# A change to a kernel

A Trainium2 kernel in Tile. Each change is traced through the code before it is run; then its result is given, and at the end why.

## The inputs

From the reference program:

~~~python
D_MODEL = 1024
BATCH = 1
SEQ = 1024
DEPTH = 1
CHUNK = 64
MEM_LEN = 256
MIX_WIDTH = D_MODEL
CONV_WIDTH = MIX_WIDTH // 2
CONV_K = 31
RWKV_WIDTH = MIX_WIDTH - CONV_WIDTH
RWKV_HEAD = 64
RWKV_HEADS = RWKV_WIDTH // RWKV_HEAD
DECAY_LORA = 32
AAA_LORA = 32
GATE_LORA = 96
N_XHEADS = 4
XHEAD_DIM = D_MODEL // N_XHEADS
D_FF = 4 * D_MODEL
RMS_EPS = 1e-6
LN_EPS = 1e-5
GN_EPS = 1e-5 * RWKV_HEAD
RWKV_COLS = 3 * RWKV_WIDTH + DECAY_LORA + AAA_LORA + GATE_LORA
IN_COLS = 2 * CONV_WIDTH + RWKV_COLS
kernel_name = 'hybrid_conformer_rwkv7_stream_block'
_drawn_inputs = setup_inputs
def setup_inputs(seed: int = 0) -> dict:
    key = jax.random.key(seed)
    ks = jax.random.split(key, 32)
    L, D = DEPTH, D_MODEL
    f32 = jnp.float32
    def nrm(k, shape, scale):
        return jax.random.normal(k, shape, f32) * scale
    def gain(k, shape):
        return 1.0 + 0.02 * jax.random.normal(k, shape, f32)
    return {
        'x': jax.random.normal(ks[0], (BATCH, SEQ, D), f32),
        'mem': jax.random.normal(ks[1], (BATCH, MEM_LEN, D), f32),
        'g_mix': gain(ks[2], (L, D)),
        'w_in': nrm(ks[3], (L, D, IN_COLS), D ** -0.5),
        'conv_w': nrm(ks[4], (L, CONV_K, CONV_WIDTH), CONV_K ** -0.5),
        'conv_b': nrm(ks[5], (L, CONV_WIDTH), 0.02),
        'conv_ln_g': gain(ks[6], (L, CONV_WIDTH)),
        'conv_ln_b': nrm(ks[7], (L, CONV_WIDTH), 0.02),
        'mu_b': jax.random.uniform(ks[8], (L, RWKV_COLS), f32, 0.0, 1.0),
        'w0': jax.random.uniform(ks[9], (L, RWKV_WIDTH), f32, -6.0, 1.0),
        'w_decay2': nrm(ks[10], (L, DECAY_LORA, RWKV_WIDTH), 0.1 * DECAY_LORA ** -0.5),
        'a0': nrm(ks[11], (L, RWKV_WIDTH), 0.1),
        'a_lora2': nrm(ks[12], (L, AAA_LORA, RWKV_WIDTH), 0.5 * AAA_LORA ** -0.5),
        'g_lora2': nrm(ks[13], (L, GATE_LORA, RWKV_WIDTH), GATE_LORA ** -0.5),
        'k_k': 0.85 + nrm(ks[14], (L, RWKV_WIDTH), 0.02),
        'k_a': 1.0 + nrm(ks[15], (L, RWKV_WIDTH), 0.02),
        'r_k': nrm(ks[16], (L, RWKV_WIDTH), 0.1),
        'lnx_g': gain(ks[17], (L, RWKV_WIDTH)),
        'lnx_b': nrm(ks[18], (L, RWKV_WIDTH), 0.02),
        'w_out': nrm(ks[19], (L, MIX_WIDTH, D), MIX_WIDTH ** -0.5),
        'g_cross': gain(ks[20], (L, D)),
        'g_mem': gain(ks[21], (L, D)),
        'wq': nrm(ks[22], (L, D, D), D ** -0.5),
        'wk': nrm(ks[23], (L, D, D), D ** -0.5),
        'wv': nrm(ks[24], (L, D, D), D ** -0.5),
        'wo': nrm(ks[25], (L, D, D), D ** -0.5),
        'g_ffn': gain(ks[26], (L, D)),
        'w_ff1': nrm(ks[27], (L, D, D_FF), D ** -0.5),
        'w_ff2': nrm(ks[28], (L, D_FF, D), D_FF ** -0.5),
        'g_final': gain(ks[29], (D,)),
    }
def setup_inputs(seed=0):
    import zlib
    import numpy as np
    out = dict(_drawn_inputs(seed))
    spreads = {}
    factors = {'g_mix': 3.513,
     'conv_b': 16.524,
     'conv_ln_g': 42.191,
     'conv_ln_b': 42.24,
     'w_decay2': 8.0,
     'a0': 3.976,
     'k_k': 64.0,
     'k_a': 8.0,
     'lnx_g': 56.778,
     'lnx_b': 51.689,
     'g_cross': 8.0,
     'g_mem': 8.0,
     'g_ffn': 17.845,
     'g_final': 8.579}
    for name, (base, spread) in spreads.items():
        noise = np.random.default_rng([zlib.crc32(name.encode()), seed]).standard_normal(out[name].shape)
        drawn = base * np.exp(spread * noise) if base else spread * noise
        out[name] = __import__('jax').numpy.asarray(drawn.astype(out[name].dtype))
    for name, factor in factors.items():
        out[name] = (out[name] * factor).astype(out[name].dtype)
    return out
~~~

## The kernel

This version passes the check below. Parts that the changes do not touch are left out, as marked.

~~~python
import math
from contextlib import ExitStack
import concourse.bass as bass
import concourse.tile as tile
from concourse import mybir
from concourse.masks import make_identity
F32 = mybir.dt.float32
F32R = mybir.dt.float32r
AF = mybir.ActivationFunctionType
ALU = mybir.AluOpType
AX = mybir.AxisListType
PSUM = bass.MemoryType.PSUM
DRAM = bass.MemoryType.DRAM
P = 128
S = 1024
D = 1024
KC = D // P
HALF = 512
M = 256
FF = 4096
TAPS = 31
HEADS = 8
N = 64
C = 64
TAPA, TAPB = 5, 4
FS = 0
F0, F1 = (2, 1, 1), (3, 3, 4)
DECAY = math.exp(-0.5)
RMS_EPS = 1e-6
LN_EPS = 1e-5
GN_EPS = 1e-5 * N
def f32(ap):
    return ap.bitcast(F32)
class Trunk:
    def __init__(self, tc, a, out, dbg=None):
        self.tc, self.nc, self.a, self.out, self.dbg = tc, tc.nc, a, out, dbg or {}
    def pool(self, name, bufs=1, **kw):
        return self.tc.tile_pool(name=name, bufs=bufs, **kw)
    def bank(self, pool, tag, bufs=None):
        kw = {} if bufs is None else {"bufs": bufs}
        return pool.tile([P, 512], F32, tag=tag, name=tag, **kw)
    def split(self, hi, lo, src):
        nc = self.nc
        nc.scalar.copy(hi, src)
        nc.vector.tensor_tensor(lo, src, f32(hi), ALU.subtract)
    def mm3(self, ps, lhs, rhs, first=True, last=True):
        nc = self.nc
        n = len(lhs)
        for k in range(n):
            (lh, ll), (rh, rl) = lhs[k], rhs[k]
            nc.tensor.matmul(ps, lh, rh, start=first and k == 0, stop=False)
            nc.tensor.matmul(ps, lh, rl, start=False, stop=False)
            nc.tensor.matmul(ps, ll, rh, start=False, stop=last and k == n - 1)
    def rstd(self, pool, var, n, shape, tag, eps, floor=None):
        nc = self.nc
        t = pool.tile(shape, F32, tag=tag + "v", name=tag + "v")
        if floor is None:
            nc.vector.tensor_scalar(t, var, 1.0 / n, eps, ALU.mult, ALU.add)
        else:
            nc.vector.tensor_scalar(t, var, floor, None, ALU.max)
        r = pool.tile(shape, F32, tag=tag + "r", name=tag + "r")
        p, w = shape[0], shape[1]
        nc.gpsimd.tensor_tensor(r, t, self.mhalf[:p, :w], ALU.pow)
        return r
    def identity(self, pc):
        nc = self.nc
        self.ident = pc.tile([P, P], F32, name="ident")
        make_identity(nc, self.ident)
        self.mhalf = pc.tile([P, 16], F32, name="mhalf")
        nc.vector.memset(self.mhalf, -0.5)
    def constants(self, pc, tmp):
# ... lines 72 to 77 left out
        prow = tmp.tile([P, P], F32, name="prow")
        nc.vector.memset(prow, 0.0)
        self.pi = {}
        at = 0
# ... lines 82 to 96 left out
        crow = tmp.tile([TAPS * 4, P], F32, name="crow")
        nc.sync.dma_start(crow, a["conv_w"][0].rearrange("t (c p) -> (t c) p", p=P))
        pp = self.bank(ps, "mm")
        nc.tensor.transpose(pp[:, 0:P], prow, self.ident)
        nc.tensor.transpose(pp[:, P : P + TAPS * 4], crow, self.ident[: TAPS * 4, : TAPS * 4])
        self.pcol = pc.tile([P, nrow], F32, name="pcol")
        nc.vector.tensor_copy(self.pcol, pp[:, 0:nrow])
        self.cw = pc.tile([P, TAPS * 4], F32, name="cw")
        nc.vector.tensor_copy(self.cw, pp[:, P : P + TAPS * 4])
        j = self.pi["mu"]
        self.omm = pc.tile([P, 14], F32, name="omm")
        nc.vector.tensor_scalar(self.omm, self.pcol[:, j : j + 14], -1.0, 1.0, ALU.mult, ALU.add)
        j = self.pi["k_a"]
        self.kam = pc.tile([P, 4], F32, name="kam")
        nc.vector.tensor_scalar(self.kam, self.pcol[:, j : j + 4], -1.0, 1.0, ALU.mult, ALU.add)
    def col(self, name, j=0, p=P):
        i = self.pi[name] + j
        return self.pcol[:p, i : i + 1]
    def mixer_constants(self, pb, tmp):
        nc, a = self.nc, self.a
        bones = tmp.tile([P, P], F32, name="bones")
# ... lines 118 to 120 left out
        self.cent = pb.tile([P, P], F32, name="cent")
        nc.vector.scalar_tensor_tensor(self.cent, bones, -1.0 / N, self.ident, ALU.mult, ALU.add)
        self.bones_r = pb.tile([P, 4, P], F32, name="bones_r")
        self.bones_k = pb.tile([P, 4, HEADS], F32, name="bones_k")
# ... lines 125 to 131 left out
        self.spread = pb.tile([HEADS, 4, P], F32, name="spread")
        nc.sync.dma_start(
            self.spread, a["k_k"][0:1, :].rearrange("o (p f) -> o p f", f=P).broadcast_to([HEADS, 4, P])
        )
        nc.gpsimd.affine_select(
            self.spread, self.spread, pattern=[[P, 4], [1, P]], compare_op=ALU.is_ge, fill=0.0,
            base=0, channel_multiplier=-N,
        )
        nc.gpsimd.affine_select(
            self.spread, self.spread, pattern=[[-P, 4], [-1, P]], compare_op=ALU.is_ge, fill=0.0,
            base=N - 1, channel_multiplier=N,
        )
        self.mask = pb.tile([P, P], F32, name="mask")
        nc.gpsimd.memset(self.mask, 1.0)
        for lo in (0, 64):
            m = self.mask[lo : lo + 64]
            nc.gpsimd.affine_select(
                m[:, 0:64], m[:, 0:64], pattern=[[1, 64]], compare_op=ALU.is_gt, fill=0.0,
                base=0, channel_multiplier=-1,
            )
            nc.gpsimd.affine_select(
                m[:, 64:128], m[:, 64:128], pattern=[[1, 64]], compare_op=ALU.is_ge, fill=0.0,
                base=0, channel_multiplier=-1,
            )
        self.reset = pb.tile([P, 8, C], F32, name="reset")
        nc.gpsimd.memset(self.reset, 1.0)
        nc.gpsimd.memset(self.reset[:, :, 0:1], 0.0)
    def lora_weights(self, pool):
        nc, a = self.nc, self.a
        self.gl2 = pool.tile([96, 512], F32, name="gl2")
        nc.sync.dma_start(self.gl2, a["g_lora2"][0])
        self.lw = {}
        for name, bias in (("w_decay2", "w0"), ("a_lora2", "a0")):
            st = pool.tile([97, 512], F32, tag="lst", name="lst")
            for i in range(3):
                nc.sync.dma_start(st[32 * i : 32 * i + 32, :], a[name][0])
            nc.sync.dma_start(st[96:97, :], a[bias][0:1, :])
            w = pool.tile([98, 512], F32R, name="l_" + name)
            nc.scalar.copy(w[0:97], st)
            nc.vector.tensor_tensor(w[64:96], st[64:96], f32(w[64:96]), ALU.subtract)
            lo = pool.tile([97, 512], F32R, tag="llo", name="llo")
            nc.vector.tensor_tensor(lo[96:97], st[96:97], f32(w[96:97]), ALU.subtract)
            nc.sync.dma_start(f32(w[97:98]), f32(lo[96:97]))
            self.lw[name] = w
    def gain(self, pool, name):
        g = pool.tile([P, D], F32, tag="g", name="g", bufs=1)
        src = self.a[name] if name == "g_final" else self.a[name][0]
        self.nc.sync.dma_start(g, src.rearrange("(o d) -> o d", o=1).broadcast_to([P, D]))
        return g
    def rms_scale(self, pool, src):
        nc = self.nc
        junk = pool.tile([P, D], F32, tag="xs", name="junk", bufs=2)
        ssq = pool.tile([P, 1], F32, tag="ssq", name="ssq", bufs=2)
        nc.scalar.activation(junk, src, AF.Square, accum_out=ssq)
        return junk, self.rstd(pool, ssq, D, [P, 1], "rs", RMS_EPS)
    def norm_T(self, pool, src, g, hi, lo, tag="mm"):
        self.features(self.norm(pool, src, g), hi, lo, tag)
    def norm(self, pool, src, g):
        t, r = self.rms_scale(pool, src)
        self.nc.vector.scalar_tensor_tensor(t, src, r, g, ALU.mult, ALU.mult)
        return t
    def features(self, t, hi, lo, tag="mm"):
        nc = self.nc
        for k in range(0, KC, 4):
            pp = self.bank(self.ps, tag, None if tag == "mm" else 2)
            for i in range(4):
                nc.tensor.transpose(pp[:, i * P : (i + 1) * P], t[:, (k + i) * P : (k + i + 1) * P], self.ident)
            self.split(hi[:, k : k + 4], lo[:, k : k + 4], pp.rearrange("p (k t) -> p k t", t=P))
    def weight(self, ring, src, shape, own=""):
        nc = self.nc
        st = ring.tile(shape, F32, tag="wst", name="wst")
        nc.sync.dma_start(st, src)
        hi = ring.tile(shape, F32R, tag=f"whi{own}", name="whi")
        lo = ring.tile(shape, F32R, tag=f"wlo{own}", name="wlo")
        nc.scalar.copy(hi, st)
        nc.gpsimd.tensor_tensor(lo, st, f32(hi), ALU.subtract)
        return hi, lo
    def cols(self, name, c0, m):
        return self.a[name][0, :, c0 : c0 + m].rearrange("(k p) n -> p k n", p=P)
    def run(self):
        tc, nc, a = self.tc, self.nc, self.a
        ctx = ExitStack()
        left, right = [], []
        def push(stack, name, bufs=1):
            cm = self.pool(name, bufs=bufs, side="right" if stack is right else None, reuse_waits="tile")
            stack.append(cm)
            return cm.__enter__()
        def pop(stack, n=1):
            for _ in range(n):
                stack.pop().__exit__(None, None, None)
        with ctx:
            dr = ctx.enter_context(self.pool("dram", space=DRAM))
            self.dz = dr.tile([6, 4, P, S], F32, name="dz")
            self.dg = dr.tile([KC, P, 4 * M], F32, name="dg")
            self.dv = dr.tile([4, 2, P, D], F32, name="dv")
            self.drp = dr
            self.dc = dr.tile([4, P, S], F32, name="dc")
            self.du = dr.tile([4, P, S], F32, name="du")
            psA = self.pool("psA", bufs=8, space=PSUM, reuse_waits="tile")
            self.ps = psA.__enter__()
            pc = push(left, "pc")
            pb = push(left, "pb")
            self.py = push(right, "py")
            pV = push(right, "pV", 2)
            ph = push(right, "ph1")
            hT = [None, self.norm_half_tiles(ph, "hT1")]
            pW = push(right, "pW", 2)
            pz = push(right, "pz")
            ph = push(right, "ph0")
            hT[0] = self.norm_half_tiles(ph, "hT0")
            pl = push(right, "pl")
            self.pm = push(left, "pMem")
            px = push(left, "px")
            self.prev = pb.tile([P, 14], F32, name="prev")
            self.taps = self.tap_steps(pV)
            self.mixer_in(pc, pb, px, pl, pW, pz, hT)
            pop(right, 2)
            pop(left)
            psA.__exit__(None, None, None)
            psB = self.pool("psB", bufs=2, space=PSUM, reuse_waits="tile")
            self.ps = psB.__enter__()
            pB = push(left, "pB")
            self.rwkv_begin(pB)
            self.side = self.pair_steps(pW, pz, hT, 1)
            self.ym = [self.py_tile(F32).rearrange("p (k t) -> p k t", t=P) for i in range(8)]
            self.fills = F0
# ... lines 258 to 269 left out
            x1 = [px1.tile([P, D], F32, name=f"x1_{i}") for i in range(8)]
            at = []
            def side():
                pw, w = push(right, "pW0"), [None, None]
                norms = self.conv_norms(pw, x1)
                for k, _ in enumerate(self.memory_side(push(right, "pM"), pw, w)):
                    if k % 3 == 2:
                        next(norms, None)
                    yield
                for _ in norms:
                    yield
                pop(right)
                yield from self.mix_steps(pw, push(right, "pX"), x1, w, at)
# ... lines 283 to 301 left out
            h1 = [[ph1.tile([P, KC, P], F32R, name=f"h1{e}{i}") for e in "hl"] for i in range(8)]
# ... lines 303 to 305 left out
            pT = push(left, "pT")
            def swap():
                pop(right)
                return self.norm_tiles(push(right, "phf"), "hf")
            hf, feed = self.attention(pT, pG, pn, h1, x1, G0, swap)
            pop(left, 2)
            pF = push(left, "pF")
            self.ffn(pF, pn, hf, x1, feed)
            pop(left, 3)
            pop(right, 3)
            psC.__exit__(None, None, None)
    def py_tile(self, dt):
        return self.py.tile([P, HALF], dt, tag="y", name="y", bufs=8)
    def norm_tiles(self, pool, name):
        t = [[pool.tile([P, KC, HALF], F32R, name=f"{name}{i}{h}") for h in range(2)] for i in ("hi", "lo")]
        return list(zip(*t))
    def norm_half_tiles(self, pool, name):
        return [pool.tile([P, KC, HALF], F32R, name=name + i) for i in ("hi", "lo")]
    def at(self, priority, fn):
        tc = self.tc
        was = tc.cur_priority
        tc.cur_priority = priority
        fn()
        tc.cur_priority = was
    def memory_in(self, px):
        nc = self.nc
        self.memT = [self.pm.tile([P, 4, M], F32, tag="ms", name="memT", bufs=2) for _ in range(2)]
        ts = []
        for i in range(2):
            t = px.tile([P, D], F32, tag="x", name="mem", bufs=4)
            nc.sync.dma_start(t, self.a["mem"][0, i * P : (i + 1) * P, :])
            _, r = self.rms_scale(px, t)
            nc.vector.tensor_scalar(t, t, r, None, ALU.mult)
            ts.append(t)
        for k in range(KC):
            pp = self.bank(self.ps, "mm")
            for i in range(2):
                nc.tensor.transpose(pp[:, i * P : (i + 1) * P], ts[i][:, k * P : (k + 1) * P], self.ident)
            nc.scalar.activation(self.memT[k // 4][:, k % 4, :], pp[:, :M], AF.Identity, scale=self.col("g_mem", k))
    def memory_side(self, pM, pw, wo):
        nc, a, ps = self.nc, self.a, self.ps
        mem = self.memT
        def m4(shape, name):
            return pM.tile(shape, F32, tag="m4", name=name, bufs=4)
        def keys(name, out):
            for g in range(4):
                pp = self.bank(ps, "mm")
                for e in range(2):
                    w = m4([P, KC, P], "wkv")
                    nc.sync.dma_start(w, self.cols(name, (2 * g + e) * P, P))
                    for k in range(KC):
                        nc.tensor.matmul(
                            pp[:, e * M : (e + 1) * M], w[:, k, :], mem[k // 4][:, k % 4, :], start=k == 0, stop=k == KC - 1
                        )
                nc.scalar.copy(out[:, 2 * g : 2 * g + 2, :], pp.rearrange("p (e m) -> p e m", m=M))
                yield
        kT = pM.tile([P, KC, M], F32, tag="kv", name="kT")
        yield from keys("wk", kT)
        for d in range(KC):
            st = m4([P, D], "wq")
            nc.sync.dma_start(st, a["wq"][0, d * P : (d + 1) * P, :])
            wT = m4([P, KC, P], "wqT")
            for g in range(2):
                pp = self.bank(ps, "mm")
                for f in range(4):
                    c = 4 * g + f
                    nc.tensor.transpose(pp[:, f * P : (f + 1) * P], st[:, c * P : (c + 1) * P], self.ident)
                nc.scalar.copy(wT[:, 4 * g : 4 * g + 4, :], pp.rearrange("p (f d) -> p f d", d=P))
                yield
            gs = m4([P, 4, M], "gs")
            for g in range(2):
                pp = self.bank(ps, "mm")
                for e in range(2):
                    f0 = 2 * (2 * g + e)
                    for f in (f0, f0 + 1):
                        nc.tensor.matmul(
                            pp[:, e * M : (e + 1) * M], wT[:, f, :], kT[:, f, :], start=f == f0, stop=f != f0
                        )
                nc.scalar.copy(gs[:, 2 * g : 2 * g + 2, :], pp.rearrange("p (e m) -> p e m", m=M))
                yield
            nc.sync.dma_start(self.dg[d], gs.rearrange("p h m -> p (h m)"))
        vT = pM.tile([P, KC, M], F32, tag="kv", name="vT")
        yield from keys("wv", vT)
        for h in range(4):
            if h == 2:
                wo[0] = self.out_weights(pw, lambda: m4([P, D], "wst")[:, 0:512], 0, 0)
            w = []
            for i in range(2):
                t = m4([P, D], "wo")
                nc.sync.dma_start(t, a["wo"][0, (2 * h + i) * P : (2 * h + i + 1) * P, :])
                w.append(t)
            for m in range(2):
                vs = m4([P, D], "vs")
                for n in range(2):
                    pp = self.bank(ps, "mm")
                    cs = slice(n * 512, n * 512 + 512)
                    for i in range(2):
                        nc.tensor.matmul(
                            pp, vT[:, 2 * h + i, m * P : (m + 1) * P], w[i][:, cs], start=i == 0, stop=i == 1
                        )
                    nc.scalar.copy(vs[:, cs], pp)
                    yield
                nc.sync.dma_start(self.dv[h, m], vs)
    def project(self, w, hT, h, m):
        wh, wl = w
        pp = self.bank(self.ps, "mm")
        hi, lo = hT[h]
        self.mm3(
            pp[:m, :],
            [(wh[:, k, :], wl[:, k, :]) for k in range(KC)],
            [(hi[:, k, :], lo[:, k, :]) for k in range(KC)],
        )
        return pp[:m, :]
    def shift_mix(self, dst, pp, j, h, m):
        nc = self.nc
        i = self.pi["mu"] + j
        mu = self.pcol[:m, i : i + 1]
        nc.scalar.activation(dst, pp, AF.Identity, scale=self.omm[:m, j : j + 1])
        nc.vector.scalar_tensor_tensor(
            dst[:, 1:HALF], pp[:, 0 : HALF - 1], mu, dst[:, 1:HALF], ALU.mult, ALU.add
        )
        if h == 0:
            nc.scalar.copy(self.prev[:m, j : j + 1], pp[:, HALF - 1 : HALF])
        else:
            nc.vector.scalar_tensor_tensor(
                dst[:, 0:1], self.prev[:m, j : j + 1], mu, dst[:, 0:1], ALU.mult, ALU.add
            )
    def mixer_in(self, pc, pb, px, pl, pW, pz, hT):
        nc, a = self.nc, self.a
        def load(i):
            t = px.tile([P, D], F32, tag="x", name="xt", bufs=4)
            nc.sync.dma_start(t, a["x"][0, i * P : (i + 1) * P, :])
            return t
        xs = [load(0)]
        g = self.gain(px, "g_mix")
        xs += [load(i) for i in range(1, 4)]
        def norm(i):
            return self.norm(px, xs[i] if i < 4 else load(i), g)
        def features(t, i):
            ts_ = slice((i % 4) * P, (i % 4) * P + P)
            self.features(t, *(z[:, :, ts_] for z in hT[i // 4]))
        def conv(c, h, wg, wv):
            pg = self.project(wg, hT, h, P)
            sg = pz.tile([P, HALF], F32, tag="z", name="sg", bufs=4)
            nc.scalar.activation(sg, pg, AF.Sigmoid)
            pv = self.project(wv, hT, h, P)
            nc.vector.tensor_tensor(sg, pv, sg, ALU.mult)
            nc.sync.dma_start(self.du[c, :, h * HALF : (h + 1) * HALF], sg)
        def conv_weights(c):
            return [self.weight(pW, self.cols("w_in", o + c * P, P), [P, KC, P]) for o in (512, 0)]
        self.identity(pc)
        t = norm(0)
        w = conv_weights(0)
        for i in range(4):
            features(t, i)
            if i < 3:
                t = norm(i + 1)
        self.constants(pc, px)
        ts = [norm(4), norm(5)]
        conv(0, 0, *w)
        self.mixer_constants(pb, px)
        features(ts.pop(0), 4)
        ts.append(norm(6))
        features(ts.pop(0), 5)
        ts.append(norm(7))
        self.lora_weights(pl)
        lora = [self.weight(pl, self.cols("w_in", o, n), [P, KC, n], e) for e, (o, n) in enumerate(((2560, 64), (2624, 96)))]
        zl = [self.lora_in(pl, lora, hT, 0)]
        features(ts.pop(0), 6)
        features(ts.pop(0), 7)
        zl[0] += (self.lora_gate(pl, lora, hT, 0),)
        conv(0, 1, *w)
        zl.append(self.lora_in(pl, lora, hT, 1) + (self.lora_gate(pl, lora, hT, 1),))
        for c in range(1, 4):
            w = conv_weights(c)
            for h in range(2):
                conv(c, h, *w)
                self.tap(2 * TAPA)
                if c == 1:
                    self.lora_out(pz, h, *zl[h])
            if c == 3:
                self.memory_in(px)
        for _ in self.pair_steps(pW, pz, hT, 0):
            self.tap(TAPA)
    def tap(self, n):
        for _ in range(n):
            next(self.taps, None)
    def tap_steps(self, pV):
        nc = self.nc
        for c in range(4):
            for h in range(2):
                t0 = h * HALF
                u = pV.tile([P, TAPS - 1 + HALF], F32, tag="u", name="u")
                if h == 0:
                    nc.gpsimd.memset(u[:, 0 : TAPS - 1], 0.0)
                    nc.sync.dma_start(u[:, TAPS - 1 :], self.du[c, :, 0:HALF])
                else:
                    nc.sync.dma_start(u, self.du[c, :, t0 - TAPS + 1 : t0 + HALF])
                acc = pV.tile([P, HALF], F32, tag="acc", name="acc")
                nc.vector.tensor_scalar(
                    acc, u[:, 0:HALF], self.cw[:, c : c + 1], self.col("conv_b", c), ALU.mult, ALU.add
                )
                yield
                for t in range(1, TAPS):
                    nc.vector.scalar_tensor_tensor(
                        acc, u[:, t : t + HALF], self.cw[:, t * 4 + c : t * 4 + c + 1], acc, ALU.mult, ALU.add
                    )
                    if t < TAPS - 1:
                        yield
                nc.sync.dma_start(self.dc[c, :, t0 : t0 + HALF], acc)
                yield
    def lora_in(self, pl, w, hT, h):
        nc = self.nc
        z = pl.tile([64, HALF], F32, tag="zl", name="zl")
        self.shift_mix(z, self.project(w[0], hT, h, 64), 12, h, 64)
        zw = pl.tile([98, HALF], F32R, tag="zw", name="zw", bufs=2)
        za = pl.tile([98, HALF], F32R, tag="za", name="za", bufs=2)
        for t in (zw, za):
            nc.gpsimd.memset(f32(t[96:98]), 1.0)
        nc.scalar.activation(z[0:32], z[0:32], AF.Tanh)
        nc.scalar.copy(zw[0:32], z[0:32])
        nc.scalar.copy(zw[64:96], z[0:32])
        nc.vector.tensor_tensor(zw[32:64], z[0:32], f32(zw[0:32]), ALU.subtract)
        nc.scalar.copy(za[32:64], z[32:64])
        nc.scalar.copy(za[64:96], z[32:64])
        nc.vector.tensor_tensor(za[0:32], z[32:64], f32(za[32:64]), ALU.subtract)
        return zw, za
    def lora_gate(self, pl, w, hT, h):
        zg = pl.tile([96, HALF], F32, tag="zg", name="zg", bufs=2)
        self.shift_mix(zg, self.project(w[1], hT, h, 96), 13, h, 96)
        self.nc.scalar.activation(zg, zg, AF.Sigmoid)
        return zg
    def lora_out(self, pz, h, zw, za, zg):
        nc = self.nc
        for i, t, w in ((3, zw, self.lw["w_decay2"]), (4, za, self.lw["a_lora2"]), (5, zg, self.gl2)):
            for p in range(4):
                pp = self.bank(self.ps, "mm")
                nc.tensor.matmul(pp, w[:, p * P : (p + 1) * P], t, start=True, stop=True)
                sg = pz.tile([P, HALF], F32, tag="z", name="sg", bufs=4)
                if i == 5:
                    nc.scalar.copy(sg, pp)
                else:
                    nc.scalar.activation(sg, pp, AF.Sigmoid)
                nc.sync.dma_start(self.dz[i, p, :, h * HALF : (h + 1) * HALF], sg)
    def pair_steps(self, pW, pz, hT, h):
        nc = self.nc
        for p in range(4):
            for i in range(3):
                j = 4 * i + p
                w = self.weight(pW, self.cols("w_in", 1024 + j * P, P), [P, KC, P])
                z = pz.tile([P, HALF], F32, tag="z", name="z", bufs=4)
                self.shift_mix(z, self.project(w, hT, h, P), j, h, P)
                nc.sync.dma_start(self.dz[i, p, :, h * HALF : (h + 1) * HALF], z)
                yield
    def conv_norms(self, pool, x1):
        nc, ps = self.nc, self.ps
        for i in range(8):
            y, st = (x1[i][:, n * HALF : n * HALF + HALF].rearrange("p (c t) -> p c t", t=P) for n in range(2))
            nc.sync.dma_start(st, self.dc[:, :, i * P : (i + 1) * P].rearrange("c p t -> p c t"))
            pp = self.bank(ps, "mm")
            for c in range(4):
                nc.tensor.transpose(pp[:, c * P : (c + 1) * P], st[:, c, :], self.ident)
            bst = pool.tile([P, 6], F32, tag="bst", name="bst")
            nc.vector.bn_stats(bst, pp)
            mv = pool.tile([P, 2], F32, tag="bmv", name="bmv")
            nc.vector.bn_aggr(mv, bst)
            r = self.rstd(pool, mv[:, 1:2], 1, [P, 1], "cn", LN_EPS)
            st = x1[i][:, HALF:]
            nc.vector.tensor_scalar(st, pp, mv[:, 0:1], r, ALU.subtract, ALU.mult)
            yield
            pp = self.bank(ps, "mm")
            for c in range(4):
                nc.tensor.transpose(pp[:, c * P : (c + 1) * P], st[:, c * P : (c + 1) * P], self.ident)
            for c in range(4):
                nc.scalar.activation(
                    y[:, c, :], pp[:, c * P : (c + 1) * P], AF.Identity, bias=self.col("conv_ln_b", c),
                    scale=self.col("conv_ln_g", c),
                )
            yield
            if i % 4 == 3:
                for j in range(i - 3, i + 1):
                    nc.scalar.activation(x1[j][:, 0:HALF], x1[j][:, 0:HALF], AF.Silu)
    BUFS = dict(AR=2, BK=2, zv=2, T=2, Z=2, WC=3, UV=4, BT=2, Yt=2)
    def tb(self, pool, shape, tag, name=None, dt=F32):
        return pool.tile(shape, dt, tag=tag, name=name or tag, bufs=self.BUFS.get(tag, 1))
    def rwkv_begin(self, pB):
        nc = self.nc
        self.pB = pB
        self.state = [pB.tile([P, 4, P], F32, name=f"S{i}") for i in range(2)]
        for t in self.state:
            nc.vector.memset(t, 0.0)
        self.turn, self.ready, self.last, self.outs = 0, {}, None, 0
        self.start = pB.tile([P, 8, 32], F32, name="start")
        line = self.tb(pB, [P, 32, 32], "PL")[0:1].rearrange("o (w a) b -> o w (a b)", w=4)
        nc.vector.memset(line, 0.0)
        for w in range(4):
            nc.vector.memset(line[:, w, w:256:36], 1.0)
        dl = self.drp.tile([4, 256], F32, name="dl")
        nc.sync.dma_start(dl.rearrange("(o w) f -> o w f", o=1), line)
        for g in range(8):
            w = 2 * (g // 4) + g % 2
            nc.sync.dma_start(
                self.start[16 * g : 16 * g + 16].rearrange("p m t -> p (m t)"), dl[w : w + 1].broadcast_to([16, 256])
            )
    def front(self, e):
        T = self.tb(self.pB, [P, 2, HEADS, P], "T")
        t = self.rwkv_prepare(self.pB, e, T, self.ym[e])
        t["Z"] = self.rwkv_solve(self.pB, T)
        self.ready[e] = t
    def chain(self, e):
        t = self.ready.pop(e)
        Yt = self.tb(self.pB, [P, HEADS, N], "Yt")
        for c in range(2):
            self.rwkv_chunk(self.pB, t, c, Yt)
            self.fill(self.fills[2])
            if c == 0 and self.last:
                self.rwkv_out(*self.last)
                self.outs += 1
        self.last = Yt, e, self.ym[e]
    def fill(self, n):
        for _ in range(n):
            next(self.side, None)
            self.tap(TAPB)
    def finish(self):
        for _ in self.side:
            self.tap(TAPB)
    def rwkv_prepare(self, pB, e, T, y):
        nc, ps = self.nc, self.ps
        tq = slice(e * P, e * P + P)
        shape = [P, 4, P]
        def load(i, tag):
            t = self.tb(pB, shape, tag)
            nc.sync.dma_start(t, self.dz[i, :, :, tq].rearrange("g p t -> p g t"))
            return t
        def flat(t):
            return t.rearrange("p g t -> p (g t)")
        def ch(t):
            return t.rearrange("p g (c t) -> p (g c) t", t=C)
        zk, sig, ar = load(1, "zk"), load(3, "sig"), load(4, "a")
        sq = self.tb(pB, shape, "s1")
        nc.scalar.activation(sq, zk, AF.Square)
        pn = self.bank(ps, "pr", 2)
        for p in range(4):
            nc.tensor.matmul(pn[0:8, 0:P], self.bones_k[:, p, :], sq[:, p, :], start=p == 0, stop=p == 3)
        rT = pB.tile([8, P], F32, tag="rT", name="rT")
        nc.scalar.copy(rT, pn[0:8, 0:P])
        nc.tensor.transpose(pn[:, P : P + 8], rT, self.ident[0:8, 0:8])
        r = self.rstd(pB, pn[:, P : P + 8], 1, [P, 8], "kn", 0.0, floor=1e-24)
        pn2 = self.bank(ps, "pr", 2)
        nc.tensor.transpose(pn2[0:8, 0:P], r, self.ident)
        rT = pB.tile([8, P], F32, tag="rT", name="rT")
        nc.scalar.copy(rT, pn2[0:8, 0:P])
        pp = self.bank(ps, "pr", 2)
        for p in range(4):
            nc.tensor.matmul(pp[:, p * P : (p + 1) * P], self.spread[:, p, :], rT, start=True, stop=True)
        kk = self.tb(pB, shape, "kk")
        nc.vector.tensor_tensor(flat(kk), pp, flat(zk), ALU.mult)
        kp = self.tb(pB, shape, "kp")
        for p in range(4):
            nc.gpsimd.tensor_scalar(kp[:, p, :], ar[:, p, :], self.col("k_a", p), self.kam[:, p : p + 1], ALU.mult, ALU.add)
        nc.vector.tensor_tensor(kp, kp, zk, ALU.mult)
        nc.vector.tensor_tensor_scan(
            flat(sig), self.reset.rearrange("p a b -> p (a b)"), flat(sig), 0.0, ALU.mult, ALU.add
        )
        W = self.tb(pB, [P, 8, C + 1], "W")
        nc.gpsimd.memset(W[:, :, 0:1], 1.0)
        nc.scalar.activation(W[:, :, 1 : C + 1], ch(sig), AF.Exp, scale=-DECAY)
        Ei = sig
        nc.scalar.activation(Ei, sig, AF.Exp, scale=DECAY)
        WC = self.tb(pB, [P, 8, 1], "WC")
        nc.scalar.copy(WC, W[:, :, C : C + 1])
        AR = self.tb(pB, [P, 8, P], "AR")
        BK = self.tb(pB, [P, 8, P], "BK")
        nc.vector.scalar_tensor_tensor(AR[:, :, 0:C], ch(kk), -1.0, W[:, :, 0:C], ALU.mult, ALU.mult)
        nc.vector.tensor_tensor(ar, ar, kk, ALU.mult)
        nc.vector.tensor_tensor(BK[:, :, 0:C], ch(ar), ch(Ei), ALU.mult)
        nc.vector.tensor_tensor(BK[:, :, C:P], ch(kp), ch(Ei), ALU.mult)
        zr = load(0, "s1")
        nc.vector.tensor_tensor(AR[:, :, C:P], ch(zr), W[:, :, 1 : C + 1], ALU.mult)
        for c in range(2):
            for o in range(2):
                pp = self.bank(ps, "pr", 2).rearrange("p (h t) -> p h t", t=P)
                rows = slice(64 * o, 64 * o + 64)
                for p in range(4):
                    nc.tensor.matmul(
                        pp[:, p, :], BK[rows, 2 * p + c, :], AR[rows, 2 * p + c, :], start=True, stop=True
                    )
                nc.vector.tensor_tensor(
                    T[:, c, 4 * o : 4 * o + 4, :], pp, self.mask.unsqueeze(1).broadcast_to([P, 4, P]), ALU.mult
                )
            self.fill(self.fills[0] if c else 0)
        nc.vector.tensor_tensor(zr, zr, kp, ALU.mult)
        pp = self.bank(ps, "pr", 2)
        for p in range(4):
            nc.tensor.matmul(pp[:, p * P : (p + 1) * P], self.bones_r[:, p, :], zr[:, p, :], start=True, stop=True)
        zv = load(2, "zv")
        nc.vector.tensor_tensor(flat(y), pp, flat(zv), ALU.mult)
        self.fill(self.fills[1])
        return dict(T=T, AR=AR, BK=BK, WC=WC, zv=zv)
    def rwkv_solve(self, pB, T):
        nc, ps = self.nc, self.ps
        Tq = T.rearrange("p c h t -> p (c h) t")
        PL = self.tb(pB, [P, 32, 32], "PL")
        for b in range(2):
            sl = slice(32 * b, 32 * b + 32)
            nc.vector.transpose(
                PL[sl].rearrange("p t (a s) -> p t a s", a=2),
                Tq[sl, :, sl].rearrange("s q t -> s t q").unsqueeze(2).broadcast_to([32, 32, 2, 16]),
            )
        nc.gpsimd.memset(PL[0:64].rearrange("p t s -> p (t s)")[:, 0:1024:33], 1.0)
        nc.scalar.copy(PL[64:128], PL[0:64])
        xt = self.tb(pB, [P, 8, 32], "xt")
        nc.gpsimd.tensor_copy(xt, self.start)
        fs = self.tb(pB, [P, 256], "fs")
        for i in range(1, 32):
            m = i // 4 + 1
            tmp = fs[:, : m * (i + 1)].rearrange("p (m j) -> p m j", j=i + 1)
            row = PL[:, i, 0 : i + 1].unsqueeze(1).broadcast_to([P, m, i + 1])
            nc.vector.tensor_tensor(tmp, xt[:, 0:m, 0 : i + 1], row, ALU.mult)
            nc.vector.tensor_reduce(xt[:, 0:m, i], tmp, AX.X, ALU.add)
        XD = self.tb(pB, [64, 16, 32], "XD")
        for h in range(2):
            nc.vector.transpose(
                XD.rearrange("t q (m a o) -> t a m o q", a=2, o=2)[:, h],
                xt[64 * h : 64 * h + 64].rearrange("p m (o q) -> p m o q", o=2),
            )
        Z = self.tb(pB, [64, 16, 64], "Z")
        for b in range(2):
            sl = slice(32 * b, 32 * b + 32)
            nc.vector.transpose(Z[sl, :, sl], XD[sl])
        nc.gpsimd.memset(Z[32:64, :, 0:32], 0.0)
        pv = self.bank(ps, "ep", 1).rearrange("p (q s) -> p q s", s=32)
        for q in range(16):
            nc.tensor.matmul(pv[32:64, q, :], Tq[0:32, q, 32:64], XD[0:32, q], start=True, stop=True)
        V = self.tb(pB, [64, 16, 32], "V")
        nc.scalar.copy(V[32:64], pv[32:64])
        pz = self.bank(ps, "ep", 1).rearrange("p (q s) -> p q s", s=32)
        for q in range(16):
            nc.tensor.matmul(pz[0:32, q, :], V[32:64, q, :], Z[32:64, q, 32:64], start=True, stop=True)
        nc.scalar.copy(Z[0:32, :, 32:64], pz[0:32])
        return Z
    def rwkv_chunk(self, pB, t, c, Yt):
        nc, ps = self.nc, self.ps
        T, AR, BK, zv, Z = t["T"], t["AR"], t["BK"], t["zv"], t["Z"]
        S0, Sn = self.state[self.turn], self.state[1 - self.turn]
        self.turn = 1 - self.turn
        if c == 0:
            pv = self.bank(ps, "cp", 1)
            for p in range(4):
                nc.tensor.matmul(pv[:, p * P : (p + 1) * P], zv[:, p, :], self.cent, start=True, stop=True)
            t["UV"] = [self.tb(pB, [P, 4, P], "UV") for _ in range(2)]
            for i, u in enumerate(t["UV"]):
                nc.gpsimd.memset(u[0:64], 0.0)
                nc.scalar.copy(u[64:128], pv[64 * i : 64 * i + 64].rearrange("t (p f) -> t p f", f=P))
        UV = t["UV"][c]
        pk = self.bank(ps, "cp", 1).rearrange("p (g f) -> p g f", f=P)
        for p in range(4):
            nc.tensor.transpose(pk[:, p, :], BK[:, 2 * p + c, :], self.ident)
        BT = self.tb(pB, [P, 4, P], "BT")
        nc.scalar.copy(BT, pk)
        py = self.bank(ps, "py", 1).rearrange("p (g f) -> p g f", f=P)
        for p in range(4):
# ... lines 768 to 770 left out
        def head(h):
            o, p = h // 4, h % 4
            return p, slice(64 * o, 64 * o + 64)
        for h in range(HEADS):
# ... lines 775 to 777 left out
            )
        Pt = self.tb(pB, [64, 4, P], "Pt")
        nc.scalar.copy(Pt[:, 0:2], py[0:64, 0:2])
        nc.vector.tensor_copy(Pt[:, 2:4], py[0:64, 2:4])
        pu = self.bank(ps, "us", 1).rearrange("p (g f) -> p g f", f=P)
        for p in range(4):
            for o in range(2):
                sl = slice(64 * o, 64 * o + 64)
                nc.tensor.matmul(pu[0:64, p, sl], Z[:, c * 8 + 4 * o + p, :], Pt[:, p, sl], start=True, stop=True)
        nc.scalar.copy(UV[0:64, 0:2], pu[0:64, 0:2])
        nc.vector.tensor_copy(UV[0:64, 2:4], pu[0:64, 2:4])
        pS = self.bank(ps, "us", 1)[:, 0:256].rearrange("p (g v) -> p g v", v=N)
        for h in range(HEADS):
            p, sl = head(h)
            nc.tensor.matmul(pS[sl, p, :], BT[:, p, sl], UV[:, p, sl], start=True, stop=True)
        wc = t["WC"].rearrange("p (g c) o -> p g (c o)", c=2)[:, :, c : c + 1].broadcast_to([P, 4, N])
        for o in range(2):
            sl = slice(64 * o, 64 * o + 64)
            nc.vector.tensor_tensor(Sn[sl, :, sl], pS[sl], S0[sl, :, sl], ALU.add)
        for o, eng in ((0, nc.vector), (1, nc.gpsimd)):
            sl = slice(64 * o, 64 * o + 64)
            eng.tensor_tensor(Sn[sl, :, sl], Sn[sl, :, sl], wc[sl], ALU.mult)
# ... lines 800 to 805 left out
        lo = 64 * c
        nc.scalar.copy(Yt[lo : lo + 64].rearrange("t h v -> t (h v)"), py[64:128].rearrange("t g f -> t (g f)"))
    def rwkv_out(self, Yt, e, y):
        nc, ps, pB = self.nc, self.ps, self.pB
        gate = self.tb(pB, [P, 4, P], "gate")
        nc.sync.dma_start(gate, self.dz[5, :, :, e * P : (e + 1) * P].rearrange("g p t -> p g t"))
        ys = self.tb(pB, [P, HEADS, N], "yl", "ys")
        nc.scalar.activation(ys, Yt, AF.Square)
        vs = pB.tile([P, HEADS], F32, tag="vs", name="vs", bufs=2)
        nc.vector.tensor_reduce(vs, ys, AX.X, ALU.add)
        r = self.rstd(pB, vs, N, [P, HEADS], "gn", GN_EPS)
        nc.vector.tensor_tensor(Yt, Yt, r.unsqueeze(2).broadcast_to([P, HEADS, N]), ALU.mult)
        yf = Yt.rearrange("p h v -> p (h v)")
        yl = self.tb(pB, [P, 4, P], "yl")
        pp = self.bank(ps, "ep", 1)
        for p in range(4):
# ... lines 822 to 830 left out
    def out_weights(self, pool, stage, part, n):
        nc = self.nc
        w = []
        for k in range(4):
# ... lines 835 to 837 left out
            hi = pool.tile([P, 512], F32R, tag=f"wh{k}", name="wohi")
            lo = pool.tile([P, 512], F32R, tag=f"wl{k}", name="wolo")
            nc.scalar.copy(hi, st)
            nc.gpsimd.tensor_tensor(lo, st, f32(hi), ALU.subtract)
            w.append((hi, lo))
        return w
    def mix_steps(self, pw, pX, x1, w, at):
        nc = self.nc
        def stage():
            return pX.tile([P, 512], F32, tag="st", name="wst", bufs=2)
        def parts(y):
            nonlocal part_turn
            part_turn = (part_turn + 1) % 3
            if part_turn:
                t = self.pm.tile([P, KC, P], F32R, tag="ms", name="ys", bufs=2)
            else:
                t = pX.tile([P, KC, P], F32R, name="ys2", tag="ys")
            self.split(t[:, 0:4], t[:, 4:8], y)
            return [(t[:, k, :], t[:, 4 + k, :]) for k in range(4)]
        def steps(*groups):
            return [(i, n) for g in groups for n in range(2) for i in g]
# ... lines 859 to 881 left out
    def keys_in(self, pG, h):
        nc = self.nc
        ghi = pG.tile([P, KC, M], F32R, tag="ghi", name="ghi")
        glo = pG.tile([P, KC, M], F32R, tag="glo", name="glo")
        for k in range(0, KC, 2):
            st = pG.tile([P, 2, M], F32, tag="gst", name="gst", bufs=2)
            nc.sync.dma_start(st, self.dg[k : k + 2, :, h * M : (h + 1) * M].rearrange("k p m -> p k m"))
            self.split(ghi[:, k : k + 2], glo[:, k : k + 2], st)
        return ghi, glo
    def attention(self, pT, pG, pn, h1, x1, G, swap):
        nc, ps = self.nc, self.ps
        scale = 256.0 ** -0.5
        for h in range(4):
            ghi, glo = G
            vhi = pT.tile([P, 2, D], F32R, tag="vhi", name="vhi", bufs=2)
            vlo = pT.tile([P, 2, D], F32R, tag="vlo", name="vlo", bufs=2)
            for m in range(2):
                st = pT.tile([P, D], F32, tag="vst", name="vst", bufs=2)
                nc.sync.dma_start(st, self.dv[h, m])
                self.split(vhi[:, m], vlo[:, m], st)
            if h < 3:
                G = self.keys_in(pG, h + 1)
            ps_ = []
            def scores(j):
# ... lines 906 to 913 left out
                mx = pT.tile([P, 2], F32, tag="mx", name="mx", bufs=4)
                nc.vector.tensor_reduce(mx, pp, AX.X, ALU.max)
                nc.vector.tensor_scalar(mx, mx, -scale, None, ALU.mult)
                pe = pT.tile([P, 2, M], F32, tag="pe", name="pe", bufs=2)
                sm = pT.tile([P, 2], F32, tag="sm", name="sm", bufs=4)
# ... lines 919 to 927 left out
            def turn(pe):
                phi, plo = (self.py_tile(F32R).rearrange("p (m t) -> p m t", m=2) for _ in range(2))
                pp = self.bank(ps, "mm")
                for m in range(2):
                    for e in range(2):
                        nc.tensor.transpose(
                            pp[:, (2 * m + e) * P : (2 * m + e + 1) * P], pe[:, e, m * P : (m + 1) * P], self.ident
                        )
                self.split(phi, plo, pp.rearrange("p (m t) -> p m t", m=2))
                ps_.append((phi, plo))
            def values(i):
                phi, plo = ps_[i // 2]
                for n in range(2):
                    cs = slice(n * 512, n * 512 + 512)
                    pp = self.bank(ps, "mm")
                    ts_ = slice((i % 2) * P, (i % 2) * P + P)
                    self.mm3(
                        pp,
                        [(phi[:, m, ts_], plo[:, m, ts_]) for m in range(2)],
                        [(vhi[:, m, cs], vlo[:, m, cs]) for m in range(2)],
                    )
                    nc.vector.tensor_tensor(x1[i][:, cs], pp, x1[i][:, cs], ALU.add)
# ... lines 950 to 958 left out
                def feed():
                    i, t = norms.pop(0)
                    ts_ = slice((i % 4) * P, (i % 4) * P + P)
                    self.features(t, *(z[:, :, ts_] for z in hf[i // 4]))
# ... lines 963 to 971 left out
    def ffn(self, pF, pn, hf, x2, feed):
        nc, a, ps = self.nc, self.a, self.ps
        G = 4
        for g in range(FF // (G * P)):
            w1, w2, act = [], [], []
            def load(j):
                f = g * G + j
                st = pF.tile([P, KC, P], F32, tag="st", name="st", bufs=3)
                nc.sync.dma_start(st, self.cols("w_ff1", f * P, P))
                wh = pF.tile([P, KC, P], F32R, tag="w1h", name="w1h", bufs=2)
                wl = pF.tile([P, KC, P], F32R, tag="w1l", name="w1l", bufs=2)
                self.split(wh, wl, st)
                w1.append((wh, wl))
                st = pF.tile([P, D], F32, tag="st", name="st", bufs=3)
                nc.sync.dma_start(st, a["w_ff2"][0, f * P : (f + 1) * P, :])
                vh = pF.tile([P, D], F32R, tag="w2h", name="w2h", bufs=G)
                vl = pF.tile([P, D], F32R, tag="w2l", name="w2l", bufs=G)
# ... lines 989 to 991 left out
            def up(j, h):
                pp = self.project(w1[j], hf, h, P)
                if h:
                    ah = pF.tile([P, HALF], F32R, tag="ah", name="ah", bufs=G)
                    al = pF.tile([P, HALF], F32R, tag="al", name="al", bufs=G)
                else:
                    ah, al = self.py_tile(F32R), self.py_tile(F32R)
                act[j][h] = ah, al
                r = pF.tile([P, HALF], F32, tag="r", name="r", bufs=2)
                nc.scalar.activation(r, pp, AF.Relu)
                nc.scalar.activation(r, r, AF.Square)
                self.split(ah, al, r)
# ... lines 1004 to 1027 left out
_INS = [
# ... lines 1029 to 1032 left out
def kernel(**inputs):
# ... lines 1034 to 1038 left out
    for name in _INS:
        v = np.ascontiguousarray(inputs[name])
        arrays[f"in_{name}_dram"] = v
        aps[name] = nc.dram_tensor(f"in_{name}_dram", v.shape, mybir.dt.from_np(v.dtype), kind="ExternalInput").ap()
    out = nc.dram_tensor("out_0_dram", (1, S, D), F32, kind="ExternalOutput").ap()
# ... lines 1044 to 1048 left out
~~~

## The check

Each version is built for the chip and then run in the instruction-level simulator with its race detector on. The run must end, and the outputs must be finite and agree with the reference within bounds. A version can fail by a data race, a semaphore race, a deadlock, NaN or inf, wrong values, a read of memory that it has not written, or a refusal by the build. The simulator fills memory that was never written with NaN and refuses most reads of bytes that still belong to an earlier tile. Tile gives a tile its slot at its first write; tiles of one tag take their slots in the order in which the code first writes them, while other ready work may be reordered; a deadlock over slots is found when the kernel is built.

## Change 1, to the kernel above

~~~diff
--- before.py
+++ after.py
@@ -199,7 +199,7 @@
             self.split(hi[:, k : k + 4], lo[:, k : k + 4], pp.rearrange("p (k t) -> p k t", t=P))
     def weight(self, ring, src, shape, own=""):
         nc = self.nc
-        st = ring.tile(shape, F32, tag="wst", name="wst")
+        st = ring.tile(shape, F32, tag="wst", name="wst", bufs=1)
         nc.sync.dma_start(st, src)
         hi = ring.tile(shape, F32R, tag=f"whi{own}", name="whi")
         lo = ring.tile(shape, F32R, tag=f"wlo{own}", name="wlo")
@@ -346,7 +346,7 @@
         nc, a, ps = self.nc, self.a, self.ps
         mem = self.memT
         def m4(shape, name):
-            return pM.tile(shape, F32, tag="m4", name=name, bufs=4)
+            return pM.tile(shape, F32, tag="m4", name=name, bufs=2)
         def keys(name, out):
             for g in range(4):
                 pp = self.bank(ps, "mm")
@@ -446,7 +446,7 @@
             self.features(t, *(z[:, :, ts_] for z in hT[i // 4]))
         def conv(c, h, wg, wv):
             pg = self.project(wg, hT, h, P)
-            sg = pz.tile([P, HALF], F32, tag="z", name="sg", bufs=4)
+            sg = pz.tile([P, HALF], F32, tag="z", name="sg", bufs=2)
             nc.scalar.activation(sg, pg, AF.Sigmoid)
             pv = self.project(wv, hT, h, P)
             nc.vector.tensor_tensor(sg, pv, sg, ALU.mult)
@@ -541,7 +541,7 @@
             for p in range(4):
                 pp = self.bank(self.ps, "mm")
                 nc.tensor.matmul(pp, w[:, p * P : (p + 1) * P], t, start=True, stop=True)
-                sg = pz.tile([P, HALF], F32, tag="z", name="sg", bufs=4)
+                sg = pz.tile([P, HALF], F32, tag="z", name="sg", bufs=2)
                 if i == 5:
                     nc.scalar.copy(sg, pp)
                 else:
@@ -553,7 +553,7 @@
             for i in range(3):
                 j = 4 * i + p
                 w = self.weight(pW, self.cols("w_in", 1024 + j * P, P), [P, KC, P])
-                z = pz.tile([P, HALF], F32, tag="z", name="z", bufs=4)
+                z = pz.tile([P, HALF], F32, tag="z", name="z", bufs=2)
                 self.shift_mix(z, self.project(w, hT, h, P), j, h, P)
                 nc.sync.dma_start(self.dz[i, p, :, h * HALF : (h + 1) * HALF], z)
                 yield
~~~

### Trace

1. The hunks, in order.
 - `weight`: staging tag `wst` gets `bufs=1`. In `pW` (pool default 2) it drops from two slots to one; in `pl` the default is already 1. The `whi` and `wlo` tags keep their counts.
 - `memory_side`, helper `m4`: tag `m4` in `pM` drops from 4 slots to 2. Its users are `wkv`, `wq`, `wqT`, `gs`, `wst`, `wo` and `vs`.
 - `conv`: tag `z` in `pz` goes from 4 slots to 2.
 - `lora_out`: the same tag, 4 to 2.
 - `pair_steps`: the same tag, 4 to 2.
 No shape, index or PSUM tag changes.

2. `wst` with one slot. Does one `weight` call need two stages at once? `st` is written by the DMA, then read by `nc.scalar.copy(hi, st)` and `nc.gpsimd.tensor_tensor(lo, st, f32(hi), ALU.subtract)`. Neither reader needs a later `st`. `conv_weights(0)` makes two calls: the second DMA waits for the first subtract. That subtract needs only `hi` and `lo`. For `conv_weights(1)`, `whi` must be free of the c=0 weight, whose last use `conv(0, 1, *w)` is written earlier. Closed; it costs only overlap.

3. `z` with two slots. In `conv`, one `sg` is live: sigmoid, multiply in place, DMA to `du`. In `lora_out`, one `sg` per pass: activation or copy, then DMA to `dz`. In `pair_steps`, one `z`: `shift_mix`, then DMA. The third tile waits for the first tile's DMA, which waits on nothing later. All three printed sites ask for the same count of 2, so the tag stays consistent. Closed.

4. `m4` in `keys`, slots A and B. Each `w` is loaded, read by 8 matmuls and dropped: g=0 uses A and B, and g=1 e=0 takes A after the matmuls of g=0 e=0. Those write `pp` and need no other `m4` tile. Closed for both `wk` and `wv`.

5. `m4` in the `d` loop. d=0: `st` in A and `wT` in B. The last reader of `st` is the transposes of g=1, which come before `gs` is first written. Those transposes write a `pp` drained into `wT`, already in place. `gs` then takes A. d=1: `st` takes B once the last matmuls on `wT(0)` end; their banks drain into `gs(0)`, already placed. `wT(1)` takes A after the DMA of `gs(0)` to `dg[0]`. The middle trip d=4 and last trip d=7 have the same pattern, with at most two live tiles. Closed.

6. `m4` in the `h` loop, h=0. `for i in range(2)` loads `wo` rows into `w[0]` and `w[1]`, which takes both slots. Then, with m=0, `vs = m4([P, D], "vs")` asks for a third tile, first written by `nc.scalar.copy(vs[:, cs], pp)` at n=0. Can either `wo` tile be released before that write? The matmul `pp, vT[:, 2 * h + i, m * P : (m + 1) * P], w[i][:, cs]` reads both for m=0,1 and n=0,1. The last reads are at m=1, n=1, the fourth `pp` of this head.

7. Can those four matmul groups all run before the first copy, so that the slot comes free? `pp = self.bank(ps, "mm")` uses the pool default. `self.side` is driven by `fill` during the RWKV phase, with `psB` at `bufs=2`, so `mm` has two banks. The printed `psB` tags are `pr` 2, `cp` 1, `py` 1, `us` 1, `ep` 1 and `mm` 2, the full 8 banks. Group (m0,n0) takes bank 0 and (m0,n1) takes bank 1. Group (m1,n0) needs bank 0, freed only by the copy into `vs(0)`. That copy waits for a slot held by `w[0]` or `w[1]`, released only after (m1,n1). The cycle is copy to `vs(0)` → slot of `w[0]` → matmul (m1,n1) → bank → copy to `vs(0)`. With four slots, the passing code had two for `wo` and two for `vs`.

8. Does any reordering break the cycle? Tiles of one tag are first written in code order, so no later tile can help, and both edges are true dependencies. `memory_side` is partly marked as left out, yet this loop is printed in full.

9. The `wst` stage at h=2, `lambda: m4([P, D], "wst")[:, 0:512]`, is drained by the `hi` copy and `lo` subtract before the `wo` tiles of that head are loaded. One tile is live at a time, subject to the unseen lines of `out_weights`. It comes after the stuck point of h=0 anyway.

10. Weighing: `wst` and `z` lose only overlap, and space shrinks throughout. Three simultaneously live `m4` tiles against two slots, with two `mm` banks, form a cycle on every schedule. The forecast is that slot allocation finds no way forward at the first `vs` copy of head 0, so the build should report a deadlock before any value is computed.

Verdict before the run: it deadlocks (chance of passing: 3 in 100).

### Result

The version deadlocked.

~~~text
DeadlockException: Deadlock detected!
Tile ys_6002 (needed by I-6003, InstTensorCopy from kernel.py::44) is waiting for a slot of tag 'ms' of pool 'pMem' (bufs=2); all of that tag's slots are held by ys_5841, ys_5859.
Tile mm_5253 (needed by I-5254, InstMatmult from kernel.py::578) is waiting for a slot of tag 'mm' (without tag= or offset=, a tile's tag is its name) of pool 'psB' (bufs=2); all of that tag's slots are held by mm_5245, mm_5249.
Tile vs_5244 (needed by I-5248, InstTensorCopy from kernel.py::406) is waiting for a slot of tag 'm4' of pool 'pM' (bufs=2); all of that tag's slots are held by wo_5240, wo_5242.
If the tiles on a line above must be live at the same time, raise bufs= for their tag or give some of them another tag.
  line 1044, in kernel: with tile.TileContext(nc, schedule_with_timeline_sim=True) as tc:
~~~

## Trying a fix

Steps 6 and 7 found it. wo_5240 and wo_5242 fill m4, so vs_5244 finds no slot for I-5248; mm_5245 and mm_5249 hold both banks. The next mm request is mm_5253, at k=41 from `conv_norms`. A repair must supply a third m4 slot; a fourth is unneeded.

~~~diff
--- before.py
+++ after.py
@@ -347,5 +347,5 @@
         mem = self.memT
         def m4(shape, name):
-            return pM.tile(shape, F32, tag="m4", name=name, bufs=2)
+            return pM.tile(shape, F32, tag="m4", name=name, bufs=3)
         def keys(name, out):
             for g in range(4):
~~~

Each head now holds two `wo` tiles and one `vs`. Both copies into `vs` free their banks, its DMA to `dv` frees the third slot, and the next `vs` can take it; the `wo` slots come free after the last matmuls. `pM` stays smaller than in the passing kernel. The one-slot `wst` and two-slot `z` have no cycle in printed lines. The left-out part of `out_weights` is a small risk. Chance of passing: 94 in 100.

The patched version passed the check.

The run confirms that a third `m4` slot cures the deadlock and that a fourth is unneeded; the patched version was not run on a chip. It gives back one of the two `m4` slots cut, and the m=1 `vs` may still have to wait for the m=0 `vs` DMA. A separate tag for `vs`, which no run tried, is another place to mend, so "A repair must supply a third m4 slot" is too strict. The `wst` and `z` cuts passed with it, neither tested alone. The remark on `out_weights` leans on left-out lines.

## Why change 1 failed

The rule comes from the stated slot order and the message: a slot is freed only after its tile's last reader, so tiles live at once need a slot each, unless their last readers can run first. The first kernel had `bufs=4` in `m4`, with two slots for `wo` and two for `vs`. Three are enough, because the `vs` of m=1 can wait for the DMA of the `vs` of m=0.

On a chip. The build stops while the instructions are being ordered, so no program exists and nothing reaches a chip.

The trace in hindsight. Steps 6 and 7 decided it. Step 7 is false in one link: "Group (m1,n0) needs bank 0". The third bank request is the `conv_norms` transpose. Yields before head 0 number 4 + 32 + 4 = 40, so m=0, n=1 yields at k=41, and 41 % 3 = 2 advances `norms` for the 14th time, into the second half of i=6. The m=1 groups queue behind that, so the cycle stands. Step 8 is false where it says that `memory_side` is partly marked as left out: it is printed in full, and the left-out lines near `side()` belong to `run`. The patched version keeps the `wst` and `z` cuts and passes, which agrees with steps 2 and 3, though neither cut was run alone. Step 9 leans on the left-out lines of `out_weights`; the patched version gets through head 2 with three slots, but no run tried that stage with two.

To carry over. When `bufs` of a tag shared by several names is cut, count the tiles live at once at each first write, then check whether the held ones can reach their last reader with the PSUM banks left. Include bank requests that interleaved generators place between.
